# A change to a kernel

A Trainium2 kernel in raw Bass. Each change is traced through the code before it is run; then its result is given, and at the end why.

## The inputs

From the reference program:

~~~python
D_MODEL = 1024
BATCH = 1
SEQ = 512
DEPTH = 2
MIX_WIDTH = D_MODEL
MLA_HEADS = 8
MLA_NOPE_DIM = 64
MLA_ROPE_DIM = 32
MLA_V_DIM = 64
MLA_Q_LORA = 384
MLA_KV_LORA = 256
MLA_WIDTH = MLA_HEADS * MLA_V_DIM
ROPE_THETA = 10000.0
Q_BLOCK = 128
CONV_CH = MIX_WIDTH - MLA_WIDTH
CONV_GROUPS = 8
CONV_K = 31
IN_COLS = MLA_Q_LORA + MLA_KV_LORA + MLA_ROPE_DIM + 2 * CONV_CH
D_FF = 2816
FFN_CONV_K = 3
EPS = 1e-6
DEPTH_2 = 1
HEAD_DIM = 64
N_HEADS = D_MODEL // HEAD_DIM
NSA_HEADS = N_HEADS // 2
SWA_HEADS = N_HEADS - NSA_HEADS
NSA_KV = 2
NSA_GROUP = NSA_HEADS // NSA_KV
SWA_KV = 2
SWA_GROUP = SWA_HEADS // SWA_KV
MIX_WIDTH_2 = (NSA_HEADS + SWA_HEADS) * HEAD_DIM
SWA_WINDOW = 128
NSA_WINDOW = 512
CMP_LEN = 32
CMP_STRIDE = 16
CMP_HIDDEN = 256
SLC_BLOCK = 64
SLC_TOPK = 16
NSA_BRANCHES = 3
BAND_QBLOCK = 128
SLC_QCHUNK = 64
CONV_WIDTH = 3
RMS_EPS = 1e-6
NEG = -1e30
BIG = 1e9
IN_WIDTH = int(sum(IN_SIZES))
IN_SPLITS = [int(v) for v in np.cumsum(IN_SIZES)[:-1]]
def setup_inputs(seed=0):
    out = dict(first_inputs(seed))
    for name, value in second_inputs(seed + 1).items():
        if name != "x":
            out[name + "_2"] = value
    return out
def setup_inputs(seed=0):
    import zlib
    import numpy as np
    out = dict(_drawn_inputs(seed))
    spreads = {}
    factors = {'g_mix': 5.745,
     'g_q': 8.0,
     'g_kv': 8.0,
     'g_conv_ln': 4.236,
     'b_conv_ln': 3.011,
     'g_ffn': 3.615,
     'b_dw_ffn': 2.997,
     'swa_sinks_2': 5.153,
     'conv_b_2': 3.495,
     'b_dw_conv': 3.233}
    for name, (base, spread) in spreads.items():
        noise = np.random.default_rng([zlib.crc32(name.encode()), seed]).standard_normal(out[name].shape)
        drawn = base * np.exp(spread * noise) if base else spread * noise
        out[name] = __import__('jax').numpy.asarray(drawn.astype(out[name].dtype))
    for name, factor in factors.items():
        out[name] = (out[name] * factor).astype(out[name].dtype)
    return out
~~~

## The kernel

This version passes the check below. Parts that the changes do not touch are left out, as marked.

~~~python
import concourse.bass as bass
from concourse import mybir
from contextlib import ExitStack, contextmanager
import numpy as np
P = 128
D, SEQ, DEPTH = 1024, 512, 2
KD = D // P
NT = SEQ // P
EPS = 1e-6
H, NOPE, ROPE, VD = 8, 64, 32, 64
HQ = NOPE + ROPE
QL, KVL = 384, 256
KQ, KKV = QL // P, KVL // P
CCH = D - H * VD
KC = CCH // P
TAPS = 31
PAD = TAPS // 2
SCALE1 = HQ ** -0.5
FF = 2816
KF = FF // P
RAW = 4
SPL = 2
SLAB = 1024
S_IN = 0
S_UQ = S_IN + 2 * KC + KQ + KKV + 1
S_UKV = S_UQ + H // 2
S_O = S_UKV + 2
S_UP = S_O + KD
S_DN = S_UP + 2 * KF
DN_K = (6, 6, 5, 5)
SLABS = S_DN + 4 * KD
GROUPS = SLABS // RAW
assert SLABS % RAW == 0 and sum(DN_K) == KF
Q_CQ = KQ + 1
Q_CKV = Q_CQ + KKV + 1
Q_VAR = Q_CKV + KC + 1
Q_O = Q_VAR + KD
Q_DN = Q_O + KD + 1
IN_ORDER = [("a", 0), ("g", 0), ("a", 1), ("g", 1), ("c", 0), ("c", 1), ("c", 2), ("c", 3), ("c", 4),
            ("a", 2), ("g", 2), ("a", 3), ("g", 3), ("r", 0)]
I_CQ, I_CKV = 7, 9
O_ORDER = (6, 7, 0, 1, 2, 3, 4, 5)
C_GMIX, C_GFFN, C_GQ, C_GKV, C_BCONV, C_GLN, C_BLN, C_BFFN, C_W0 = 0, 8, 16, 19, 21, 25, 29, 33, 77
C_CONV = 128
TAPS_ALONE = 8
def tap_order():
    left = {c: 0 for c in range(KC)}
    order = [(0, k) for k in range(TAPS_ALONE)]
    left[0] = TAPS_ALONE
    for c in range(1, KC):
        while left[c - 1] < TAPS:
            order += [(c - 1, left[c - 1]), (c, left[c])]
            left[c - 1], left[c] = left[c - 1] + 1, left[c] + 1
    return order + [(KC - 1, k) for k in range(left[KC - 1], TAPS)]
TAP_ORDER = tap_order()
C_W1, C_W2 = 256, 300
LCOLS = 384
C2 = LCOLS * DEPTH
H2, HD2, KV2 = 8, 64, 2
CL, CS, CHID = 32, 16, 256
NC = (SEQ - CL) // CS + 1
# ... lines 62 to 64 left out
ROPED = [("kc", 0, 512), ("ks", 0, 768), ("kw", 0, 1024), ("kx", 0, 1816)] + \
    [("qn", j, j * P) for j in range(4)] + [("qx", j, 1304 + j * P) for j in range(4)]
T_ORDER = [("vc", 0, 640)] + ROPED
NG = 3 * H2
VG_COLS = ((0, 896, 128), (128, 1152, 128 + NG), (256 + NG, 1944, 128))
VG, VG_K = 384 + NG, 2
S2_V = len(T_ORDER)
S2_CMP = S2_V + KD // VG_K
JS = CL // 2
S2_O = S2_CMP + 2 * JS // 4
S2_UP = S2_O + KD
S2_DN = S2_UP + 2 * KF
G2 = DEPTH * GROUPS
SC_CMP, SC_SLC, SC_WIN, SC_SWA = range(4)
PAIRS = H2 // 2
UNITS = [(b, c, t) for c in range(PAIRS) for t in range(NT) for b in (SC_SLC, SC_WIN)] + \
    [(SC_SWA, c, t) for c in range(PAIRS) for t in range(NT)]
U_NSA = 2 * PAIRS * NT
def keys_of(b, t):
    return (max(0, t - 1), min(2, t + 1)) if b == SC_SWA else (0, t + 1)
HALVES = [0]
for _b, _c, _t in UNITS:
    HALVES.append(HALVES[-1] + (keys_of(_b, _t)[1] + 1) // 2)
K_EYE, K_SWAP, K_DIAG, K_PREV, K_CMP, K_ROWV, K_INVF, K_TURN, K_SIGN, K_COS, K_SIN = (
    0, 128, 256, 384, 512, 512 + NT * NC, 637, 638, 639, 640, 1152)
KCOLS = 1664
class Tally:
    def __init__(self, sem, before, per):
        self.sem, self.before, self.per = sem, before, per
    def at(self, layer, n):
        return layer * self.per + (n + self.before)
class Link:
    def __init__(self, eng, sem):
        self.eng, self.sem, self.base, self.n, self.total = eng, sem, 0, 0, 0
    def __call__(self, ins):
        self.n += 1
        self.total += 1
        ins.then_inc(self.sem, 1)
        self.eng.wait_ge(self.sem, self.base + self.n)
    @contextmanager
    def loop(self, trips, per):
        outer, before = self.base + self.n, self.total
        with self.eng.Fori(0, trips) as i:
            self.base, self.n = i * per + outer, 0
            yield i
            assert self.total - before == per, (self.total - before, per)
        self.base, self.n, self.total = outer + trips * per, 0, before + trips * per
def build(nc, A, out):
    f32, f32r, bf16, i32 = mybir.dt.float32, mybir.dt.float32r, mybir.dt.bfloat16, mybir.dt.int32
    ALU, ACT, AX = mybir.AluOpType, mybir.ActivationFunctionType, mybir.AxisListType
    ctx = ExitStack()
    with ctx:
        def sb(name, shape, dt=f32):
            return ctx.enter_context(nc.sbuf_tensor(name, shape, dt))
        def sem(name):
            return ctx.enter_context(nc.semaphore(name))
        x = sb("x", [P, KD, SEQ])
        H_HI = -(-nc.sbuf_base // 32) * 32
# ... lines 123 to 129 left out
        lc = sb("lc", [P, LCOLS])
        ones = sb("ones", [P, P])
        epsc = sb("epsc", [P, 1])
        r_in = sb("r_in", [P, NT])
# ... lines 134 to 149 left out
        coef = sb("coef", [P, 2 * H2])
        eye = const[:, K_EYE:K_EYE + P]
        ARENA = 88 * 1024
        A0 = -(-nc.sbuf_base // 32) * 32
        sb("arena", [P, ARENA // 4 + 8])
        def at(name, shape, off, dt=f32):
            n = int(np.prod(shape[1:])) * 4
            assert off + n <= ARENA, (name, off + n)
            return nc.alloc_sbuf_tensor_at(name, shape, dt, offset=A0 + off)
        KB = 1024
        x_in = at("x_in", [P, NT, D], 0)
        rows = at("rows", [P, 9, P], 16 * KB)
        pos_i = at("pos_i", [P, SEQ], 24 * KB, i32)
        ang = at("ang", [P, SEQ], 26 * KB)
        turns = at("turns", [P, SEQ], 28 * KB)
        sq_in = at("sq_in", [P, D], 30 * KB)
        spread = at("spread", [P, NT, P], 34 * KB)
        xsq = at("xsq", [P, 4, SEQ], 54 * KB)
        craw = at("craw", [P, KQ + KKV, SEQ], 0)
        y = at("y", [P, NT, H * VD], 0)
        c_hi = at("c_hi", [P, KQ + KKV, SEQ], 10 * KB, f32r)
        c_lo = at("c_lo", [P, KQ + KKV, SEQ], 20 * KB, f32r)
        pr = at("pr", [P, 3, SEQ], 10 * KB)
        pt = at("pt", [P, 2, SEQ], 20 * KB)
        qT = at("qT", [P, H, SEQ], 30 * KB)
        kT = at("kT", [P, H, SEQ], 46 * KB)
        vN = at("vN", [P, NT, H * VD], 62 * KB)
        yq = at("yq", [P, KC, 2, SEQ], 30 * KB, f32r)
        uq = at("uq", [P, KC, 2, SEQ], 46 * KB, f32r)
        u_pad = at("u_pad", [P, KC, SEQ + 2 * PAD], 70 * KB)
        cacc = at("cacc", [P, KC, SEQ], 79 * KB)
        a_hi = at("a_hi", [P, KF, SEQ], 0, f32r)
        a_lo = at("a_lo", [P, KF, SEQ], 44 * KB, f32r)
        qn = at("qn", [P, 4, SEQ], 0)
        qx = at("qx", [P, 4, SEQ], 8 * KB)
        k2 = {n: at(f"k2_{n}", [P, KV2, SEQ], (16 + 4 * i) * KB) for i, n in enumerate(("ks", "kw", "kx"))}
        kc_rot = at("kc_rot", [P, SEQ], 28 * KB)
# ... lines 187 to 207 left out
        bank = [ctx.enter_context(nc.psum_tensor(f"bank{i}", [P, SEQ], f32)) for i in range(8)]
        STAT = bank[7]
        C_B, CT_B = ((bank[4], bank[5]), (bank[2], bank[3])), (bank[6], bank[7])
        S2_B = ((bank[0], bank[1]), (bank[2], bank[3]))
        S_B, T_B, O_B, Y_B = (bank[4], bank[5]), (bank[6], bank[0]), (bank[1], bank[2]), bank[3]
        OUT_B = ((0, 1), (2, 3), (4, 6), (0, 1))
        OUT_T = ((1, 4), (2, 5), (3, 6), (7, 8))
        UQ_B, K_B, V_B = ((0, 1), (2, 3), (4, 5), (0, 6)), (4, 2), (0, 1, 3, 6)
        raw_ready = [sem(f"raw_ready{i}") for i in range(RAW)]
        def tally(name, before=0, per=0):
            return Tally(sem(name), before, per)
        hi_ready = tally("hi_ready", 0, SLABS)
        lo_ready = tally("lo_ready", RAW, SLABS)
        slab_used = tally("slab_used", 0, SLABS)
        loaded = [sem(f"loaded{i}") for i in range(3)]
        rows_ready = [sem(f"rows_ready{i}") for i in range(DEPTH + 1)]
        in_done = tally("in_done")
        spread_done = tally("spread_done")
        xsq_done, xsq_used = tally("xsq_done"), tally("xsq_used")
        setup_t = tally("setup_t")
        cols_done = tally("cols_done")
        trig_arg, trig_sin, trig_done = tally("trig_arg"), tally("trig_sin"), tally("trig_done")
        fixed = tally("fixed")
        fixed_p = tally("fixed_p")
        x_done = tally("x_done", KD, 2 * KD)
        ssq_done = tally("ssq_done", 0, Q_DN)
        stat_done = tally("stat_done", 0, 6)
        rstd_done = tally("rstd_done", 0, 5)
        xs_done = tally("xs_done", 0, KD)
        lc_done = tally("lc_done", 0, 1)
        op_f = tally("op_f", 0, KD + KQ + KKV)
        op_hi = tally("op_hi", 0, 2 * KD + KQ + KKV)
        op_lo = tally("op_lo", 0, 2 * KD + KQ + KKV)
        sig_done = tally("sig_done", 0, KC)
        u_done = tally("u_done", 0, KC)
        c_copy = tally("c_copy", 0, KQ + KKV)
        kr_done, kr_spread = tally("kr_done", 0, 1), tally("kr_spread", 0, 2)
        qn_done = tally("qn_done", 0, H)
        qr_done = tally("qr_done", 0, H)
        kp_done = tally("kp_done", 0, H // 2 - 1)
        vp_done = tally("vp_done", 0, NT - 1)
        k_done = tally("k_done", 0, H)
        v_done = tally("v_done", 0, NT)
        ukv_ready = [sem(f"ukv_ready{i}") for i in range(2)]
        o_even = tally("o_even", 0, KD // 2)
        tap_done = tally("tap_done", 0, KC * TAPS)
        ST = H * NT
# ... lines 255 to 264 left out
        y_lo = tally("y_lo", 0, KC)
        cen_done = tally("cen_done", 0, KC)
        ln_done = tally("ln_done", 0, KC)
        u_f = tally("u_f", 0, KC)
# ... lines 269 to 298 left out
        def kview(ap):
            return ap.rearrange("l (k p) n -> p (l k) n", p=P)
        d_in, d_uq, d_ukv, d_o, d_up, d_dn = (kview(A[n]) for n in ("w_in", "w_uq", "w_ukv", "w_o", "w_up", "w_down"))
        d_in2, d_out2, d_up2, d_dn2 = (kview(A[n]) for n in ("w_in_2", "w_out_2", "w_up_2", "w_down_2"))
        def rows_of(ap):
            return ap.rearrange("(r c) -> r c", c=P)
        ROWS = [[] for _ in range(DEPTH + 1)]
        def put(c, src):
            assert c % P + src.shape[0] <= P
            ROWS[c // LCOLS].append((rows[c % P:c % P + src.shape[0], c // P, :], src))
# ... lines 309 to 323 left out
        JOINED = (S_IN + IN_ORDER.index(("c", 0)), S_O + 5)
        def slot(n0, k, n):
            return raw[:, n0 % RAW, 0:k * n].rearrange("p (k n) -> p k n", k=k)
        def parts(n0, k, n):
            return tuple(w[:, n0 % SPL, 0:k * n].rearrange("p (k n) -> p k n", k=k) for w in (w_hi, w_lo))
# ... lines 329 to 350 left out
        def _(sp):
            def load(g, n0, dst, src):
                if n0 not in JOINED or isinstance(g, int):
                    sp.wait_ge(lo_ready.sem, g * RAW + (n0 + (n0 + 1 in JOINED and not isinstance(g, int)) - RAW + 1 + lo_ready.before))
                sp.dma_start(dst, src).then_inc(raw_ready[n0 % RAW], 16)
            def load_up(g, s0, i, src, k0):
                for s in range(4):
                    load(g, s0 + s, slot(s0 + s, KD, P),
                         src[:, bass.ds(k0, KD), bass.ds(i * (2 * P) + (s // 2 * P + s % 2 * FF), P)])
            def load_down(g, s0, i, src, k0):
                for s in range(8):
                    load(g, s0 + s, slot(s0 + s, DN_K[s % 4], P),
                         src[:, bass.ds(k0 + sum(DN_K[:s % 4]), DN_K[s % 4]), bass.ds(i * (2 * P) + s // 4 * P, P)])
# ... lines 364 to 397 left out
            for i in range(KD // VG_K):
# ... lines 399 to 401 left out
                for o, c, n in more:
                    sp.dma_start(to[:, :, o:o + n], of[:, :, c:c + n]).then_inc(vg_ready[(S2_V + i) % RAW], 16)
            sp.wait_ge(x_done.sem, x_done.at(DEPTH, 0))
            for dst, t in ((w2k[:, :, 0:HD2], 0), (w2k[:, :, HD2:], 0), (w2v[:, :, :], 1)):
                sp.dma_start(dst, A["cmp_w2_2"][0, t].rearrange("(m p) n -> p m n", p=P)).then_inc(w2_ready, 16)
# ... lines 407 to 422 left out
        def _(pe):
            mm = nc.tensor.matmul
            def mm3(o, w, m, start, stop):
                (wh, wl), (mh, ml) = w, m
                mm(o, wh, mh, start=start, stop=False)
                mm(o, wh, ml, start=False, stop=False)
                return mm(o, wl, mh, start=False, stop=stop)
            def slab_ready(g, n0):
                pe.wait_ge(lo_ready.sem, g * RAW + (n0 + 1 + lo_ready.before))
            def sums(L, n_ready, n_free):
                pe.wait_ge(ssq_done.sem, ssq_done.at(L, n_ready - 1))
                if n_free is not None:
                    pe.wait_ge(rstd_done.sem, rstd_done.at(L, n_free))
                mm(STAT[:, :], ones[:, :], ssq[:, :], start=True, stop=False)
                pe.wait_ge(ssq_done.sem, ssq_done.at(L, n_ready))
                mm(STAT[:, :], ones[:, :], sq[:, :], start=False, stop=True).then_inc(stat_done.sem, 1)
            def sums_ring(n_free, use):
                pe.wait_ge(rstd_done.sem, rstd_done.at(N, n_free))
                for c in range(KD):
                    pe.wait_ge(xsq_done.sem, use * KD + c + 1)
                    last = mm(STAT[:, :], ones[:, :], xsq[:, c % 4, :], start=c == 0, stop=c == KD - 1)
                    last.then_inc(xsq_used.sem if c < KD - 1 else stat_done.sem, 1)
            def turn_rows(b):
                pe.wait_ge(rows_ready[b], 16 * len(ROWS[b]))
                for q in range(3):
                    last = nc.tensor.transpose(bank[4 + b][:, q * P:(q + 1) * P], rows[:, 3 * b + q, :], eye)
                last.then_inc(setup_t.sem, 1)
# ... lines 450 to 459 left out
            pe.wait_ge(spread_done.sem, 1)
            mm(STAT[:, :], ones[:, :], spread[:, :, :].rearrange("p t n -> p (t n)"), start=True, stop=True).then_inc(stat_done.sem, 1)
            for b in range(1, DEPTH + 1):
                turn_rows(b)
            def up_slab(g, L, i, s, s0, order, k0, between=None):
                slab_ready(g, s0 + s)
                pe.wait_ge(z_done.sem, z_done.at(L, i * 4 + (s - 3)))
                w = parts(s0 + s, KD, P)
                for n, k in enumerate(order):
                    if k0 is not None:
                        pe.wait_ge(op_lo.sem, op_lo.at(L, k0 + n + 1))
                    last = mm3(bank[s][:, :], (w[0][:, k, :], w[1][:, k, :]), (h_hi[:, k, :], h_lo[:, k, :]),
                               n == 0, n == KD - 1)
                last.then_inc(slab_used.sem, 1)
            def up(g, L, i, s0, order):
                for s in range(4):
                    up_slab(g, L, i, s, s0, order, None)
            def down(g, L, i, s0, xn, behind=None):
                for s in range(8):
                    m = s // 4
# ... lines 480 to 491 left out
            with pe.Fori(0, DEPTH) as L:
                g = L * GROUPS
                for i, (kind, j) in enumerate(IN_ORDER):
# ... lines 495 to 510 left out
                    if i == I_CKV:
                        sums(L, Q_CKV, 2)
                pe.wait_ge(c_copy.sem, c_copy.at(L, KQ + KKV))
                for j in range(H // 2):
                    slab_ready(g, S_UQ + j)
# ... lines 516 to 527 left out
                    last.then_inc(slab_used.sem, 1)
                pe.wait_ge(op_lo.sem, op_lo.at(L, KD + KQ + KKV))
                slab_ready(g, S_UKV)
                w = parts(S_UKV, KKV, H * NOPE)
# ... lines 532 to 540 left out
                def scores(s):
                    h, t = divmod(s, NT)
                    if s == 0:
                        pe.wait_ge(qr_done.sem, qr_done.at(L, 6))
                        pe.wait_ge(k_done.sem, k_done.at(L, H - 2))
                    if s >= 2:
                        pe.wait_ge(e_done.sem, e_done.at(L, s - 1))
                    if t == 0 and h in (1, H // 2):
                        pe.wait_ge(kr_spread.sem, kr_spread.at(L, 1 + h // (H // 2)))
                    mm(S_B[s % 2][:, :], qT[0:HQ, h, t * P:(t + 1) * P], kT[0:HQ, h, :],
                       start=True, stop=True).then_inc(s_done.sem, 1)
# ... lines 552 to 564 left out
                def turn(s):
                    pe.wait_ge(e_done.sem, e_done.at(L, s + 1))
                    if s == 0:
                        pe.wait_ge(v_done.sem, v_done.at(L, NT))
                    if s >= 2:
                        pe.wait_ge(pt_done.sem, pt_done.at(L, s - 1))
                    for k in range(NT):
                        last = nc.tensor.transpose(T_B[s % 2][:, k * P:(k + 1) * P], pr[:, s % 3, k * P:(k + 1) * P], eye)
                    last.then_inc(t_done.sem, 1)
                def values(s):
                    h = s // NT
                    pe.wait_ge(pt_done.sem, pt_done.at(L, s + 1))
                    if s == 1:
                        pe.wait_ge(k_done.sem, k_done.at(L, H))
                    if s >= 2:
                        pe.wait_ge(y_done.sem, y_done.at(L, s - 1))
                    for k in range(NT):
                        last = mm(O_B[s % 2][:, 0:VD], pt[:, s % 2, k * P:(k + 1) * P], vN[:, k, h * VD:(h + 1) * VD],
                                  start=k == 0, stop=k == NT - 1)
                    last.then_inc(o_done.sem, 1)
                def y_chunk(c):
                    pe.wait_ge(y_done.sem, y_done.at(L, 2 * NT * (c + 1)))
                    if c >= 1:
                        pe.wait_ge(y_lo.sem, y_lo.at(L, c))
                    for t in range(NT):
                        last = nc.tensor.transpose(Y_B[:, t * P:(t + 1) * P], y[:, t, c * P:(c + 1) * P], eye)
                    last.then_inc(yt_done.sem, 1)
# ... lines 592 to 600 left out
                def wo(m, z, k0, k1):
                    n0 = S_O + 4 * z + (m // 2 if z == 0 else O_ORDER.index(m) // 2)
                    w = parts(n0, KC, 2 * P)
                    for k in range(k0, k1):
                        kk = KC * z + k
                        last = mm3(bank[m][:, :], [p[:, k, m % 2 * P:(m % 2 + 1) * P] for p in w],
                                   [(uq if z else yq)[:, k, x, :] for x in range(2)], kk == 0, kk == KD - 1)
                    return last
                slab_ready(g, S_O)
                pe.wait_ge(y_lo.sem, y_lo.at(L, KC - 1))
                for m in range(2):
                    wo(m, 0, 0, KC - 1)
                pe.wait_ge(y_lo.sem, y_lo.at(L, KC))
                for m in range(2):
                    last = wo(m, 0, KC - 1, KC)
                last.then_inc(slab_used.sem, 1)
                pe.wait_ge(tap_done.sem, tap_done.at(L, KC * TAPS))
                pe.wait_ge(rstd_done.sem, rstd_done.at(L, 3))
                for c in range(KC):
                    last = mm(STAT[:, :], ones[:, :], cacc[:, c, :], start=c == 0, stop=c == KC - 1)
                last.then_inc(stat_done.sem, 1)
                for m in range(2, KD - 2):
                    if m % 2 == 0:
                        slab_ready(g, S_O + m // 2)
                    last = wo(m, 0, 0, KC)
                    if m % 2 == 1:
                        last.then_inc(slab_used.sem, 1)
                pe.wait_ge(cen_done.sem, cen_done.at(L, KC))
                sums(L, Q_VAR, None)
                slab_ready(g, S_O + 3)
                wo(KD - 2, 0, 0, KC)
                pe.wait_ge(rstd_done.sem, rstd_done.at(L, 4))
                wo(KD - 1, 0, 0, KC).then_inc(slab_used.sem, 1)
                for i, m in enumerate(O_ORDER):
                    if i % 2 == 0:
                        slab_ready(g, S_O + 4 + i // 2)
                    for k in range(KC):
                        if i == 0:
                            pe.wait_ge(u_lo.sem, u_lo.at(L, k + 1))
                        last = wo(m, 1, k, k + 1)
                    last.then_inc(o_even.sem if i % 2 == 0 else slab_used.sem, 1)
                up_slab(g, L, 0, 0, S_UP, O_ORDER, KD + KQ + KKV)
                pe.wait_ge(ssq_done.sem, ssq_done.at(L, Q_O))
                pe.wait_ge(rstd_done.sem, rstd_done.at(L, 4))
                mm(STAT[:, :], ones[:, :], ssq[:, :], start=True, stop=False)
                pe.wait_ge(xs_done.sem, xs_done.at(L, KD))
                mm(STAT[:, :], ones[:, :], tz[:, (KD - 1) % 4, :], start=False, stop=True).then_inc(stat_done.sem, 1)
                for s in range(1, 4):
                    up_slab(g, L, 0, s, S_UP, O_ORDER, None)
                with pe.Fori(1, KF // 2) as i:
                    up(g + i, L, i, S_UP, O_ORDER)
                with pe.Fori(0, KD // 2) as i:
                    down(g + i * 2, L, i, S_DN, KD)
                sums(L, Q_DN, None)
            N = DEPTH
            sums_ring(1, 0)
            def swap_halves(r):
                pe.wait_ge(rc_done.sem, r + 2)
                if r >= 2:
                    pe.wait_ge(rope_done.sem, r - 1)
                mm(bank[4 + r % 2][:, :], const[:, K_SWAP:K_SWAP + P], tz[:, r % 2, :], start=True, stop=True)\
                    .then_inc(sw_done.sem, 1)
            for i in range(len(T_ORDER)):
# ... lines 664 to 686 left out
            def cmp_hidden(t):
                pe.wait_ge(xe_l.sem, t + 1)
                for q in range(JS // 4):
                    n0 = S2_CMP + t * (JS // 4) + q
                    slab_ready(G2, n0)
                    w = parts(n0, 4, CHID)
                    for jj in range(4):
                        j = 4 * q + jj
                        last = mm3(bank[6 + t][:, 0:CHID], [z[:, t, j:j + 2, :].rearrange("p a c -> p (a c)") for z in (xe_hi, xe_lo)],
                                   [z[:, jj, :] for z in w], j == 0, j == JS - 1)
                    last.then_inc(slab_used.sem, 1)
            def cmp_turn(t):
                pe.wait_ge(hidc_done.sem, t + 1)
                for m in range(2):
                    last = nc.tensor.transpose(bank[2 + t][:, m * 64:m * 64 + 2 * NC], hidc[0:2 * NC, t, m * P:(m + 1) * P],
                                               const[0:2 * NC, K_EYE:K_EYE + 2 * NC])
                last.then_inc(hid_t.sem, 1)
# ... lines 704 to 721 left out
            def half(h):
                return slice(h % 2 * HD2, (h % 2 + 1) * HD2)
            def cmp_scores(t):
                pe.wait_ge(kv_done.sem, 2)
                if t >= 2:
                    pe.wait_ge(cs_sub.sem, t - 1)
                for h in range(H2):
                    v = h // (H2 // KV2)
                    last = mm(C_B[t % 2][h % 2][:, h // 2 * NC:(h // 2 + 1) * NC], qn[half(h), h // 2, t * P:(t + 1) * P],
                              kcT[half(h), v * NC:(v + 1) * NC], start=True, stop=True)
                last.then_inc(cs_mm.sem, 1)
            def cmp_turned(t):
                pe.wait_ge(coef_done.sem, t + 1)
                if t >= 1:
                    pe.wait_ge(ct_done.sem, 2 * t)
                for h in range(H2):
                    last = nc.tensor.transpose(CT_B[h // 4][0:NC, h % 4 * P:(h % 4 + 1) * P],
                                               cs[:, t % 2, h * NC:(h + 1) * NC], eye)
                    if h % 4 == 3:
                        last.then_inc(ct_mm.sem, 1)
# ... lines 742 to 809 left out
            def out_part(m, k0, k1):
                w = parts(S2_O + m, KD, P)
                for k in range(k0, k1):
                    if m == 0:
                        pe.wait_ge(op_lo.sem, op_lo.at(N, KD + k + 1))
                    last = mm3(bank[m % 2][:, :], (w[0][:, k, :], w[1][:, k, :]), (h_hi[:, k, :], h_lo[:, k, :]),
                               k == 0, k == KD - 1)
                return last
# ... lines 818 to 833 left out
            for k in range(KD):
                pe.wait_ge(xsq_done.sem, KD + k + 1)
                last = mm(STAT[:, :], ones[:, :], xsq[:, k % 4, :], start=k == 0, stop=k == KD - 1)
                last.then_inc(xsq_used.sem if k < KD - 1 else stat_done.sem, 1)
                pe.wait_ge(op_lo.sem, op_lo.at(N, 2 * KD + k + 1))
                for s in range(2):
# ... lines 840 to 849 left out
            def turn_x(n):
                t, b = divmod(n, 2)
                if n >= 4:
                    pe.wait_ge(xt_done.sem, n - 3)
                for c in range(4):
                    last = nc.tensor.transpose(bank[n % 4][:, c * P:(c + 1) * P], x[:, 4 * b + c, t * P:(t + 1) * P], eye)
                last.then_inc(xt_t.sem, 1)
# ... lines 857 to 860 left out
            def turn_mix(t, c):
                return nc.tensor.transpose(bank[OUT_B[t][c // 4]][:, c % 4 * P:(c % 4 + 1) * P], mixg[:, c, t * P:(t + 1) * P], eye)
            pe.wait_ge(mixg_done.sem, KD - 1)
            def turn_ahead(t):
                for c in range(KD - 1):
                    last = turn_mix(t, c)
                    if c == 3:
                        last.then_inc(out_t.sem, 1)
# ... lines 869 to 888 left out
        def _(act):
            A_ = nc.scalar.activation
            link = Link(act, act_link)
            act.wait_ge(fixed_p.sem, 1)
            for dst, src in ROWS[0]:
                act.dma_start(dst, src).then_inc(rows_ready[0], 16)
            def split(L, g, n0):
                act.wait_ge(raw_ready[n0 % RAW], (g + (n0 // RAW + 1)) * 16)
                if isinstance(g, int) and g == G2 and S2_V <= n0 < S2_CMP:
                    act.wait_ge(vg_ready[n0 % RAW], 16 * (len(VG_COLS) - 1))
                if not isinstance(g, int) and S_UKV <= n0 < S_O:
                    act.wait_ge(ukv_ready[n0 - S_UKV], (L + 1) * 16)
                if n0 >= SPL:
                    act.wait_ge(slab_used.sem, g * RAW + (n0 - SPL + 1))
                for dst, src in split_aps(g, n0):
                    last = A_(dst(w_hi), src(raw), ACT.Copy)
                last.then_inc(hi_ready.sem, 1)
            def log_exp_table():
                nc.scalar.preload_act_table_set("natural_log_exp_and_others")
            def inv_root(L, n_stat, n, width, table=False):
                if table:
                    log_exp_table()
                act.wait_ge(stat_done.sem, stat_done.at(L, n_stat))
                link(A_(rstd[:, n % 2, :], STAT[:, :], ACT.Ln, bias=epsc[:, :], scale=1.0 / width))
                A_(rstd[:, n % 2, :], rstd[:, n % 2, :], ACT.Exp, scale=-0.5).then_inc(rstd_done.sem, 1)
            def op_high(L, n, dst, c):
                act.wait_ge(op_f.sem, op_f.at(L, n + 1))
                A_(dst, tz[:, c % 4, :], ACT.Copy).then_inc(op_hi.sem, 1)
            def gain_high(L, n_x, m, gain):
                act.wait_ge(x_done.sem, x_done.at(L, n_x))
                A_(h_hi[:, m, :], x[:, m, :], ACT.Copy, scale=gain).then_inc(op_hi.sem, 1)
            def col_rows(b, n_turn):
                act.wait_ge(setup_t.sem, n_turn)
                A_(cols[:, b * LCOLS:(b + 1) * LCOLS], bank[4 + b][:, 0:LCOLS], ACT.Copy).then_inc(cols_done.sem, 1)
# ... lines 923 to 929 left out
            for t in range(NT):
                if t >= 1:
                    act.wait_ge(in_done.sem, t)
                A_(sq_in[:, :], x_in[:, t, :], ACT.Square, accum_out=r_in[:, t:t + 1]).then_inc(in_done.sem, 1)
            act.wait_ge(in_done.sem, NT)
            link(A_(r_in[:, :], r_in[:, :], ACT.Ln, bias=epsc[:, :], scale=1.0 / D))
# ... lines 936 to 955 left out
            with link.loop(DEPTH, 5) as L:
# ... lines 957 to 959 left out
                for i, (kind, j) in enumerate(IN_ORDER):
# ... lines 961 to 963 left out
                    if kind == "g":
                        if j >= 2:
                            act.wait_ge(u_done.sem, u_done.at(L, j - 1))
                            act.wait_ge(op_lo.sem, op_lo.at(L, KD + KQ + (j - 2) * KKV))
                        A_(tz[:, j % 2, :], bank[i % 7][:, :], ACT.Sigmoid).then_inc(sig_done.sem, 1)
                        if j == KC - 1:
# ... lines 970 to 989 left out
                for i in range(H // 2):
# ... lines 991 to 994 left out
                    for e in range(2):
                        A_(kT[0:NOPE, 2 * i + e, :], bank[K_B[i % 2]][e * NOPE:(e + 1) * NOPE, :],
                           ACT.Copy).then_inc(k_done.sem, 1)
                split(L, g, S_UKV + SPL)
                act.wait_ge(kr_done.sem, kr_done.at(L, 1))
                def spread_rope(a, b):
                    A_(kT[64:96, a:b, :], kT[64:96, 0:1, :].to_broadcast([32, b - a, SEQ]), ACT.Copy).then_inc(kr_spread.sem, 1)
                def attend(s):
                    if s < ST:
                        act.wait_ge(nm_done.sem, nm_done.at(L, s + 1))
                        if s >= 3:
                            act.wait_ge(t_done.sem, t_done.at(L, s - 2))
                        if s >= 4:
                            act.wait_ge(r_done.sem, r_done.at(L, s - 3))
                        A_(pr[:, s % 3, :], S_B[s % 2][:, :], ACT.Exp, bias=nmax[:, s % 4:s % 4 + 1],
                           accum_out=rsum[:, s % 4:s % 4 + 1]).then_inc(e_done.sem, 1)
                    if s == 0:
                        spread_rope(1, H // 2)
                    if s == NT:
                        spread_rope(H // 2, H)
                    if 2 <= s <= ST + 1:
                        q = s - 2
                        act.wait_ge(t_done.sem, t_done.at(L, q + 1))
                        if q >= 2:
                            act.wait_ge(o_done.sem, o_done.at(L, q - 1))
                        A_(pt[:, q % 2, :], T_B[q % 2][:, :], ACT.Copy).then_inc(pt_done.sem, 1)
                    if s >= 2 * NT + 4 and (s - 4) % (2 * NT) == 0:
                        c = (s - 4) // (2 * NT) - 1
                        act.wait_ge(yt_done.sem, yt_done.at(L, c + 1))
                        A_(yq[:, c, 0, :], Y_B[:, :], ACT.Copy).then_inc(y_hi.sem, 1)
                attend(0)
                attend(1)
                for t in range(NT):
                    if t < NT - 1:
                        act.wait_ge(vp_done.sem, vp_done.at(L, t + 1))
                    else:
                        act.wait_ge(slab_used.sem, g * RAW + (S_UKV + 2))
                    A_(vN[:, t, :], bank[V_B[t]][:, :], ACT.Copy).then_inc(v_done.sem, 1)
                split(L, g, S_UKV + 1 + SPL)
                for s in range(2, ST + 5):
                    attend(s)
                for i in range(3):
                    split(L, g, S_O + i + SPL)
                inv_root(L, 5, 1, CCH)
                nc.scalar.preload_act_table(ACT.Silu)
                for c in range(KC):
                    act.wait_ge(ln_done.sem, ln_done.at(L, c + 1))
                    A_(tz[:, c, :], cacc[:, c, :], ACT.Silu, bias=lc[:, C_BLN + c:C_BLN + c + 1]).then_inc(u_f.sem, 1)
                for c in range(KC):
                    act.wait_ge(u_f.sem, u_f.at(L, c + 1))
                    A_(uq[:, c, 0, :], tz[:, c, :], ACT.Copy).then_inc(u_hi.sem, 1)
                split(L, g, S_O + 3 + SPL)
                for i, m in enumerate(O_ORDER):
                    if i % 2 == 1:
                        split(L, g, S_O + 4 + i // 2 + SPL)
                    gain_high(L, i + 1, m, lc[:, C_GFFN + m:C_GFFN + m + 1])
                    if i == 0:
                        act.wait_ge(u_lo.sem, u_lo.at(L, KC))
                    if i >= 4:
                        act.wait_ge(ssq_done.sem, ssq_done.at(L, Q_O - KD + i - 2))
                    A_(tz[:, i % 4, :], x[:, m, :], ACT.Square).then_inc(xs_done.sem, 1)
                inv_root(L, 6, 0, D, table=True)
                nc.scalar.preload_act_table(ACT.Silu)
                with act.Fori(0, KF // 2) as i:
                    up(g + i, L, i, S_UP, lambda ch: lc[:, bass.ds(ch + C_W1, 1)],
                       lambda ch: lc[:, bass.ds(ch + C_BFFN, 1)], ACT.Silu)
                with act.Fori(0, KD // 2) as i:
                    for s in range(8):
                        split(L, g + i * 2, S_DN + s + SPL)
                A_(lc[:, :], cols[:, bass.ds((L + 1) * LCOLS, LCOLS)], ACT.Copy).then_inc(lc_done.sem, 1)
                inv_root(L, 7, 0, D, table=True)
            N = DEPTH
            def squares_ring(nx, use, gains=None):
                for c in range(KD):
                    act.wait_ge(x_done.sem, x_done.at(N, nx + c + 1))
                    if c >= 4:
                        act.wait_ge(xsq_used.sem, use * (KD - 1) + c - 3)
                    A_(xsq[:, c % 4, :], x[:, c, :], ACT.Square).then_inc(xsq_done.sem, 1)
                    if gains is not None:
                        gain_high(N, nx + c + 1, c, cols[:, gains + c:gains + c + 1])
            squares_ring(0, 0)
# ... lines 1076 to 1078 left out
            def step2(n0):
                split(N, G2, n0 + SPL)
                act.wait_ge(slab_used.sem, G2 * RAW + n0 + 1)
# ... lines 1082 to 1172 left out
            act.wait_ge(x_done.sem, x_done.at(N, 3 * KD))
            A_(tz[:, 3, :], zr[:, 1, :], ACT.Square).then_inc(last_sq.sem, 1)
            act.wait_ge(col_stat.sem, 1)
            link(A_(r_in[:, :], STAT[:, 0:NT], ACT.Ln, bias=epsc[:, :], scale=1.0 / D))
            A_(r_in[:, :], r_in[:, :], ACT.Exp, scale=-0.5).then_inc(col_root.sem, 1)
        @block.vector
        def _(dve):
            v = nc.vector
            link = Link(dve, dve_link)
            def col(c):
                return lc[:, c:c + 1]
            def split(g, n0):
                dve.wait_ge(hi_ready.sem, g * RAW + (n0 + 1))
                for dst, src in split_aps(g, n0):
                    last = v.tensor_tensor(dst(w_lo), src(raw), dst(w_hi).bitcast(f32), ALU.subtract)
                last.then_inc(lo_ready.sem, 1)
            def op_gen(L, n0, count, src, gcol, rn, hi, lo, before=None):
                for c in range(count + 1):
                    if c < count:
# ... lines 1192 to 1226 left out
            link(v.tensor_scalar(ang[:, :], ang[:, :], turns[:, 0:1], 3.1415925, ALU.add, ALU.min))
            v.tensor_scalar(ang[:, :], ang[:, :], -3.1415925, None, ALU.max).then_inc(trig_arg.sem, 1)
            for c in range(KD):
                dve.wait_ge(setup_t.sem, 1 + c + 1)
# ... lines 1231 to 1236 left out
            dve.wait_ge(trig_sin.sem, 1)
            v.tensor_scalar(trig[:, :], trig[:, :], const[:, K_SIGN:K_SIGN + 1], None, ALU.mult).then_inc(trig_done.sem, 1)
            dve.wait_ge(trig_done.sem, 1)
            dve.wait_ge(stat_done.sem, 1)
            v.tensor_copy(rstd[:, 0, :], STAT[:, :]).then_inc(rstd_done.sem, 1)
            def up(g, L, i, s0, shifts, tap, n_root):
                for j in range(2):
# ... lines 1244 to 1278 left out
            with link.loop(DEPTH, 1 + H // 2 + 2 * KF) as L:
# ... lines 1280 to 1335 left out
                def attend(s):
                    if s < ST:
                        dve.wait_ge(s_done.sem, s_done.at(L, s + 1))
                        if s >= 4:
                            dve.wait_ge(e_done.sem, e_done.at(L, s - 3))
                        v.tensor_reduce(nmax[:, s % 4:s % 4 + 1], S_B[s % 2][:, :], AX.X, ALU.max, negate=True).then_inc(nm_done.sem, 1)
                    if 1 <= s <= ST:
                        q = s - 1
                        dve.wait_ge(e_done.sem, e_done.at(L, q + 1))
                        if q >= 4:
                            dve.wait_ge(y_done.sem, y_done.at(L, q - 3))
                        v.reciprocal(rinv[:, q % 4:q % 4 + 1], rsum[:, q % 4:q % 4 + 1]).then_inc(r_done.sem, 1)
                    if 4 <= s < ST + 4:
                        q = s - 4
                        h, t = divmod(q, NT)
                        dve.wait_ge(o_done.sem, o_done.at(L, q + 1))
                        dve.wait_ge(r_done.sem, r_done.at(L, q + 1))
                        v.tensor_scalar(y[:, t, h * VD:(h + 1) * VD], O_B[q % 2][:, 0:VD], rinv[:, q % 4:q % 4 + 1], None,
                                        ALU.mult).then_inc(y_done.sem, 1)
                    if s >= 2 * NT + 5 and (s - 5) % (2 * NT) == 0:
                        c = (s - 5) // (2 * NT) - 1
                        dve.wait_ge(y_hi.sem, y_hi.at(L, c + 1))
                        v.tensor_tensor(yq[:, c, 1, :], Y_B[:, :], yq[:, c, 0, :].bitcast(f32), ALU.subtract).then_inc(y_lo.sem, 1)
# ... lines 1359 to 1367 left out
                dve.wait_ge(tap_done.sem, tap_done.at(L, KC * TAPS))
                dve.wait_ge(stat_done.sem, stat_done.at(L, 4))
                for c in range(KC):
                    v.scalar_tensor_tensor(cacc[:, c, :], STAT[:, :], -1.0 / CCH, cacc[:, c, :], ALU.mult, ALU.add).then_inc(cen_done.sem, 1)
                for i in range(1, 3):
                    split(g, S_O + i + SPL)
                dve.wait_ge(cen_done.sem, cen_done.at(L, KC))
                dve.wait_ge(rstd_done.sem, rstd_done.at(L, 4))
                for c in range(KC):
# ... lines 1377 to 1383 left out
                def low(i):
                    n = KD + KQ + KKV + i
                    dve.wait_ge(op_hi.sem, op_hi.at(L, n + 1))
                    m = O_ORDER[i]
                    v.scalar_tensor_tensor(h_lo[:, m, :], x[:, m, :], col(C_GFFN + m), h_hi[:, m, :].bitcast(f32),
                                           ALU.mult, ALU.subtract).then_inc(op_lo.sem, 1)
                for i, m in enumerate(O_ORDER):
                    if i % 2 == 0:
                        dve.wait_ge(o_even.sem, o_even.at(L, i // 2 + 1))
                    else:
                        dve.wait_ge(slab_used.sem, g * RAW + (S_O + 4 + i // 2 + 1))
                    v.tensor_tensor(x[:, m, :], bank[m][:, :], x[:, m, :], ALU.add).then_inc(x_done.sem, 1)
                    if i >= 1:
# ... lines 1397 to 1410 left out
            N = DEPTH
# ... lines 1412 to 1432 left out
            def blocks_low(t):
                dve.wait_ge(xe_h.sem, t + 1)
                v.tensor_tensor(xe_lo[:, t, :, :], xe[:, t, :, :], xe_hi[:, t, :, :].bitcast(f32), ALU.subtract)\
                    .then_inc(xe_l.sem, 1)
# ... lines 1437 to 1479 left out
            def cmp_back(t):
                e = slice(t % 2 * H2, (t % 2 + 1) * H2)
                dve.wait_ge(cs_exp.sem, t + 1)
                link(v.tensor_reduce(csum[:, e], cs[:, t % 2, :].rearrange("p (h c) -> p h c", h=H2), AX.X, ALU.add))
                link(v.reciprocal(csum[:, e], csum[:, e]))
                gate = gates[:, t * NG:(t + 1) * NG].rearrange("p (h b) -> p b h", b=3)[:, 0, :]
                link(v.tensor_tensor(coef[:, e], csum[:, e], gate, ALU.mult))
                if t == 0:
                    link(v.tensor_scalar(coef[:, e], coef[:, e], const[:, K_ROWV:K_ROWV + 1], None, ALU.mult))
                sc = cs[:, t % 2, :].rearrange("p (h c) -> p h c", h=H2)
                v.tensor_tensor(sc, sc, coef[:, e].rearrange("p (h o) -> p h o", o=1).to_broadcast([P, H2, NC]),
                                ALU.mult).then_inc(coef_done.sem, 1)
# ... lines 1492 to 1497 left out
            def evict(c):
                if c < PAIRS:
                    last_unit, src, dst = 2 * NT * (c + 1) - 1, bank[6 + c % 2], yn[:, c, :]
                else:
                    last_unit, src, dst = U_NSA + NT * (c - PAIRS + 1) - 1, bank[6], yw[:, c - PAIRS, :]
                dve.wait_ge(o_done.sem, o_done.at(N, last_unit + 1))
                v.tensor_copy(dst, src[:, :]).then_inc(y_done.sem, 1)
            def op_first(n, src, gcol, rn, slot):
                v.scalar_tensor_tensor(tz[:, slot, :], src, cols[:, gcol:gcol + 1], rstd[:, rn, :],
                                       ALU.mult, ALU.mult).then_inc(op_f.sem, 1)
            def op_low(n, c, slot):
                dve.wait_ge(op_hi.sem, op_hi.at(N, n + 1))
                v.tensor_tensor(h_lo[:, c, :], tz[:, slot, :], h_hi[:, c, :].bitcast(f32), ALU.subtract).then_inc(op_lo.sem, 1)
            for s in range(len(UNITS) + 4):
# ... lines 1512 to 1522 left out
                if 1 <= s <= len(UNITS):
# ... lines 1524 to 1533 left out
                    for e in range(2):
                        o = pr2[:, u % 3, e, 0:n]
                        v.tensor_scalar(o, o, rinv[:, st + e:st + e + 1], None, ALU.mult).then_inc(r_done.sem, 1)
                c = s - (U_NSA + 7)
                if 0 <= c <= PAIRS:
# ... lines 1539 to 1566 left out
            with link.loop(KF // 2, 4) as i:
                up(i + G2, N, i, S2_UP, (-2, -1), lambda n, ch: cols[:, bass.ds(ch + (C2_W0, C2_W1)[n], 1)], 6)
            with dve.Fori(0, KD // 2 - 1) as i:
                down2(i * 2 + G2, i, 8)
            down2(G2 + KD - 2, KD // 2 - 1, 8 - SPL)
# ... lines 1572 to 1578 left out
        def _(pool):
            p = nc.gpsimd
            link = Link(pool, pool_link)
            p.memset(rows[:, :, :], 0.0).then_inc(fixed_p.sem, 1)
            def zero(L, stat):
                if stat is not None:
                    pool.wait_ge(stat_done.sem, stat_done.at(L, stat))
                one = ones[:, 0:1].to_broadcast([P, SEQ])
                p.tensor_tensor(ssq[:, :], one, one, ALU.subtract).then_inc(ssq_done.sem, 1)
            def square(chunk, n):
                pool.wait_ge(ssq_done.sem, n)
                link(p.tensor_tensor(sq[:, :], chunk, chunk, ALU.mult))
                p.tensor_tensor(ssq[:, :], ssq[:, :], sq[:, :], ALU.add).then_inc(ssq_done.sem, 1)
            def square_last(chunk, n):
                pool.wait_ge(ssq_done.sem, n)
                p.tensor_tensor(sq[:, :], chunk, chunk, ALU.mult).then_inc(ssq_done.sem, 1)
            def squares(L, n0, count, chunk, ready, stat):
                zero(L, stat)
                for c in range(count):
                    ready(c)
                    (square if c < count - 1 else square_last)(chunk(c), ssq_done.at(L, n0 + c))
            def squares_down(L, chunk, stat, n0, nx, last):
                zero(L, stat)
                with link.loop(KD // 2 - 1, 2) as i:
                    for m in range(2):
                        pool.wait_ge(x_done.sem, x_done.at(L, i * 2 + (nx + m + 1)))
                        square(chunk(i, m), ssq_done.at(L, i * 2 + (n0 + m)))
                for c in range(KD - 2, KD - (not last)):
                    pool.wait_ge(x_done.sem, x_done.at(L, nx + c + 1))
                    (square if c < KD - 1 else square_last)(chunk(KD // 2 - 1, c % 2), ssq_done.at(L, n0 + c))
            pool.wait_ge(fixed.sem, 1)
            with link.loop(DEPTH, KQ + KKV + KC + KD - 4) as L:
                squares(L, Q_CQ - KQ, KQ, lambda c: craw[:, c, :], lambda c: pool.wait_ge(c_copy.sem, c_copy.at(L, c + 1)), 1)
                squares(L, Q_CKV - KKV, KKV, lambda c: craw[:, KQ + c, :],
                        lambda c: pool.wait_ge(c_copy.sem, c_copy.at(L, KQ + c + 1)), 2)
                squares(L, Q_VAR - KC, KC, lambda c: cacc[:, c, :],
                        lambda c: pool.wait_ge(cen_done.sem, cen_done.at(L, c + 1)), 3)
                zero(L, 5)
                for c in range(KD - 1):
                    pool.wait_ge(xs_done.sem, xs_done.at(L, c + 1))
                    pool.wait_ge(ssq_done.sem, ssq_done.at(L, Q_O - KD + c + 1))
                    p.tensor_tensor(ssq[:, :], ssq[:, :], tz[:, c % 4, :], ALU.add).then_inc(ssq_done.sem, 1)
                squares_down(L, lambda i, m: x[:, bass.ds(i * 2 + m, 1), :].rearrange("p a n -> p (a n)"), 6, Q_DN - KD, KD, True)
            N = DEPTH
            squares(N, 1, PAIRS, lambda c: yn[:, c, :], lambda c: pool.wait_ge(y_done.sem, y_done.at(N, c + 1)), 1)
            squares(N, PAIRS + 2, PAIRS, lambda c: yw[:, c, :],
                    lambda c: pool.wait_ge(y_done.sem, y_done.at(N, PAIRS + c + 1)), 3)
            n_mix = 2 * (PAIRS + 1)
            squares(N, n_mix + 1, KD, lambda c: mix[:, c, :], lambda c: pool.wait_ge(mix_done.sem, c + 1), 4)
            squares_down(N, lambda i, m: zr[:, m, :], 5, n_mix + KD + 2, 2 * KD, False)
_INS = ["x", "positions", "g_mix", "w_in", "g_q", "w_uq", "g_kv", "w_ukv", "w_dw_conv", "b_dw_conv", "g_conv_ln",
        "b_conv_ln", "w_o", "g_ffn", "w_up", "w_dw_ffn", "b_dw_ffn", "w_down", "g_final", "w_in_2", "w_out_2",
        "attn_pre_norm_2", "attn_post_norm_2", "nsa_out_norm_2", "swa_out_norm_2", "cmp_pos_2", "cmp_w1_2",
        "cmp_w2_2", "swa_sinks_2", "ffn_pre_norm_2", "ffn_post_norm_2", "w_up_2", "conv_w_2", "conv_b_2",
        "w_down_2"]
def constants():
# ... lines 1635 to 1637 left out
    k[r, K_SWAP + (r // HD2) * HD2 + (r + HD2 // 2) % HD2] = 1
    k[:, K_DIAG:K_DIAG + P] = np.where(r[None, :] > r[:, None], -1e30, 0)
    k[:, K_PREV:K_PREV + P] = np.where(r[None, :] <= r[:, None], -1e30, 0)
    ends = np.arange(NC) * CS + CL - 1
    for t in range(NT):
        k[:, K_CMP + t * NC:K_CMP + (t + 1) * NC] = np.where(ends[None, :] <= t * P + r[:, None], 0, -1e30)
    k[:, K_ROWV] = r >= CL - 1
    i = np.arange(ROPE // 2, dtype=np.float32)
    inv = (1.0 / (np.float32(10000.0) ** (i * 2 / np.float32(ROPE)))).astype(np.float32)
    k[:, K_INVF] = np.tile(inv, 8)
# ... lines 1648 to 1653 left out
    a = np.arange(SEQ, dtype=np.float32)[None, :] * np.tile(inv, P // half)[:, None]
# ... lines 1655 to 1657 left out
def kernel(**inputs):
    import concourse.bacc as bacc
    from concourse.bass_utils import run_bass_kernel_spmd
    nc = bacc.Bacc("TRN2", target_bir_lowering=False, num_devices=1)
    arrays = {n: np.ascontiguousarray(inputs[n]) for n in _INS}
    arrays["consts"] = constants()
    aps = {n: nc.dram_tensor(f"in_{n}", a.shape, mybir.dt.from_np(a.dtype), kind="ExternalInput").ap()
           for n, a in arrays.items()}
    out = nc.dram_tensor("out", (1, SEQ, D), mybir.dt.float32, kind="ExternalOutput").ap()
    build(nc, aps, out)
    r = run_bass_kernel_spmd(nc, [{f"in_{n}": a for n, a in arrays.items()}], core_ids=[0])
    return r.results[0]["out"]
~~~

## The check

Each version is built for the chip and then run in the instruction-level simulator with its race detector on. The run must end, and the outputs must be finite and agree with the reference within bounds. A version can fail by a data race, a semaphore race, a deadlock, NaN or inf, wrong values, a read of memory that it has not written, or a refusal by the build. The simulator fills memory that was never written with NaN and refuses most reads of bytes that still belong to an earlier tile.

## Change 1, to the kernel above

~~~diff
--- before.py
+++ after.py
@@ -33,7 +33,7 @@
 assert SLABS % RAW == 0 and sum(DN_K) == KF
 Q_CQ = KQ + 1
 Q_CKV = Q_CQ + KKV + 1
-Q_VAR = Q_CKV + KC + 1
+Q_VAR = Q_CKV
 Q_O = Q_VAR + KD
 Q_DN = Q_O + KD + 1
 IN_ORDER = [("a", 0), ("g", 0), ("a", 1), ("g", 1), ("c", 0), ("c", 1), ("c", 2), ("c", 3), ("c", 4),
@@ -165,6 +165,7 @@
         sq_in = at("sq_in", [P, D], 30 * KB)
         spread = at("spread", [P, NT, P], 34 * KB)
         xsq = at("xsq", [P, 4, SEQ], 54 * KB)
+        csq = at("csq", [P, 4, SEQ], 54 * KB)
         craw = at("craw", [P, KQ + KKV, SEQ], 0)
         y = at("y", [P, NT, H * VD], 0)
         c_hi = at("c_hi", [P, KQ + KKV, SEQ], 10 * KB, f32r)
@@ -233,6 +234,7 @@
         ssq_done = tally("ssq_done", 0, Q_DN)
         stat_done = tally("stat_done", 0, 6)
         rstd_done = tally("rstd_done", 0, 5)
+        vsq_done = tally("vsq_done", 0, KC)
         xs_done = tally("xs_done", 0, KD)
         lc_done = tally("lc_done", 0, 1)
         op_f = tally("op_f", 0, KD + KQ + KKV)
@@ -626,7 +628,10 @@
                     if m % 2 == 1:
                         last.then_inc(slab_used.sem, 1)
                 pe.wait_ge(cen_done.sem, cen_done.at(L, KC))
-                sums(L, Q_VAR, None)
+                for c in range(KC):
+                    pe.wait_ge(vsq_done.sem, vsq_done.at(L, c + 1))
+                    last = mm(STAT[:, :], ones[:, :], csq[:, c, :], start=c == 0, stop=c == KC - 1)
+                last.then_inc(stat_done.sem, 1)
                 slab_ready(g, S_O + 3)
                 wo(KD - 2, 0, 0, KC)
                 pe.wait_ge(rstd_done.sem, rstd_done.at(L, 4))
@@ -1033,7 +1038,11 @@
                 split(L, g, S_UKV + 1 + SPL)
                 for s in range(2, ST + 5):
                     attend(s)
-                for i in range(3):
+                split(L, g, S_O + SPL)
+                for c in range(KC):
+                    act.wait_ge(cen_done.sem, cen_done.at(L, c + 1))
+                    A_(csq[:, c, :], cacc[:, c, :], ACT.Square).then_inc(vsq_done.sem, 1)
+                for i in range(1, 3):
                     split(L, g, S_O + i + SPL)
                 inv_root(L, 5, 1, CCH)
                 nc.scalar.preload_act_table(ACT.Silu)
@@ -1607,12 +1616,10 @@
                     pool.wait_ge(x_done.sem, x_done.at(L, nx + c + 1))
                     (square if c < KD - 1 else square_last)(chunk(KD // 2 - 1, c % 2), ssq_done.at(L, n0 + c))
             pool.wait_ge(fixed.sem, 1)
-            with link.loop(DEPTH, KQ + KKV + KC + KD - 4) as L:
+            with link.loop(DEPTH, KQ + KKV + KD - 3) as L:
                 squares(L, Q_CQ - KQ, KQ, lambda c: craw[:, c, :], lambda c: pool.wait_ge(c_copy.sem, c_copy.at(L, c + 1)), 1)
                 squares(L, Q_CKV - KKV, KKV, lambda c: craw[:, KQ + c, :],
                         lambda c: pool.wait_ge(c_copy.sem, c_copy.at(L, KQ + c + 1)), 2)
-                squares(L, Q_VAR - KC, KC, lambda c: cacc[:, c, :],
-                        lambda c: pool.wait_ge(cen_done.sem, cen_done.at(L, c + 1)), 3)
                 zero(L, 5)
                 for c in range(KD - 1):
                     pool.wait_ge(xs_done.sem, xs_done.at(L, c + 1))
~~~

### Trace

1. The hunks in order:
   - `Q_VAR = Q_CKV` shifts `Q_O` and `Q_DN`, and so the period of `ssq_done`.
   - `csq` is a new arena name, `[P, 4, SEQ]` f32 at 54 KB.
   - `vsq_done` is a new tally with period KC.
   - PE: `sums(L, Q_VAR, None)` becomes four `ones` x `csq` matmuls into `STAT` (bank 7), with one `stat_done` increment.
   - ACT: the three splits are cut into one, then four Square activations from `cacc` into `csq`, then the other two.
   - Pool: the variance `squares` is dropped, and the link count becomes `KQ + KKV + KD - 3`.

2. Numbering of `ssq_done`. KQ=3 and KKV=2 give Q_CQ=4, Q_CKV=7, Q_VAR=7, Q_O=15, Q_DN=24. Pool increments in one trip: zero plus 3 squares reach 4; zero plus 2 reach 7; `zero(L, 5)` reaches 8; seven adds reach 15; zero of `squares_down` reaches 16; eight squares reach 24. The period equals Q_DN=24, so the count holds.
   - The first add waits `Q_O - KD + c + 1` = 8, the zero. The last (c=6) waits 14 and makes 15.
   - `squares_down` has n0 = Q_DN - KD = 16, so its first square waits 16 and its last waits 23.
   - ACT at i=4 waits `Q_O - KD + i - 2` = 9, the add that consumed `tz` slot 0. At i=7 it waits 12, the add of slot 3. Both match the slots being overwritten.
   - Layer 1 begins at 24. The final part uses `at(N, n)` = 48 + n, which agrees with two trips.

3. Link count on Pool. `square` links once and `square_last` does not. KQ gives 2, KKV gives 1, the nested loop gives 3 trips of 2, and the tail c=6 gives 1. That is 10, and 3+2+8-3 = 10. The assertion in `loop` is satisfied; the old 13 had three more from the removed block.

4. Waits on other engines that left with the Pool block: `stat_done` 3 before its zero, and `cen_done` before each chunk. Could `zero(L, 5)` overwrite `ssq` while PE still reads it for the CKV sum? It waits `stat_done.at(L, 5)`, a later PE matmul's increment. The Trainium skill's tensor engine page says matmuls complete in program order, so the read behind stat 3 is over. Increment 8 also follows increment 7: PE waited on 7 in `sums(L, Q_CKV, 2)` before it reached stat 5. The next Pool write of `sq` comes after stat 6, later still. Nothing else that is printed relied on the dropped waits.

5. `stat_done` numbering. The setup gives 1; trip 0 gives CQ 2, CKV 3, mean 4, variance 5, FFN 6, down 7. The new code increments once, after the last of four matmuls, so the variance is still number 5. `inv_root(L, 5, 1, CCH)` reads the full sum. `rstd_done` is untouched.

6. Bank 7. The mean goes into `STAT` (stat 4), and DVE reads it in four `scalar_tensor_tensor` instructions, each with a `cen_done` increment. PE has `pe.wait_ge(cen_done.sem, cen_done.at(L, KC))` before the `csq` matmul with `start=True`. ACT's Ln reads `STAT` after stat 5, and PE waits `rstd_done.at(L, 4)` before `wo(KD - 1, ...)`, hence before the next use of `STAT`. The group c=0..3 has start only at 0 and stop at 3, with no other matmul to bank 7 inside it. The bank is never shared at one time.

7. Bytes of `csq`: 4 x 512 x 4 = 8192, from 54 KB to 62 KB. Within the attention half this covers `kT` heads 4 to 7 (46..62 KB) and `uq` chunks 2 and 3. `vN` begins at 62 KB, `yq` ends at 46 KB, `u_pad` starts at 70 KB and `cacc` at 79 KB, so none of these is touched. The bound of 88 KB holds.

8. Are the reads of `kT` finished when ACT writes `csq`? ACT first ran `attend(31)`, which waits `nm_done` 32; DVE issued that after `s_done` 32, the increment on the last scores matmul, which is the last reader. Both ACT's copies into `kT` and the scores that read them precede this chain. In layer 1, partitions 96..127 of this range last belonged to `a_lo`; PE's layer 0 down matmuls precede the scores in order, and DVE's earlier work precedes its `nm_done` increments on its FIFO queue. The write lands on dead bytes.

9. Is `uq` written too soon over `csq`? Its high halves are ACT copies after `inv_root(L, 5, ...)`, which waits for the last `csq` matmul through stat 5. The DVE lines that write the low halves are not printed in full; `u_lo` must depend on the high half, since it subtracts from it, but those exact lines are in 1377-1383. The high-half order is certain. The unprinted lines were not altered, and DVE waits `rstd_done.at(L, 4)` ahead of them, which already implies stat 5. That closes the low halves as well.

10. `cacc` as an ACT input. The centring write of chunk c carries `cen_done`, and ACT waits `cen_done.at(L, c + 1)` before it squares chunk c. The next writer of `cacc` is the normalisation on DVE, after `rstd_done` 4; ACT issues that increment after stat 5, and PE reached stat 5 only through `vsq_done` 4. No overwrite can pass the reads.

11. `vsq_done` has one incrementer, ACT: 1..4 in layer 0, 5..8 in layer 1. PE waits c+1, then 4+c+1. Each `csq` chunk is written before its read, and the layer 1 writes follow the layer 0 reads through stat 5. Each wait has one possible set of increments.

12. Deadlock around the moved wait. ACT now blocks on `cen_done` before splitting S_O+3 and S_O+4. DVE's centring needs `tap_done` and stat 4. PE issues stat 4 after `slab_ready(g, S_O)`, `y_lo` KC, `tap_done` and `rstd_done` 3. S_O and S_O+1 were split by ACT at `split(L, g, S_UKV + SPL)` and `split(L, g, S_UKV + 1 + SPL)`. `y_lo` needs `y_hi`, given inside `attend` up to s=36, also done. The first split, S_O+2, waits `slab_used` S_O+1, which PE gives after `wo` for m=0,1, before stat 4.

13. Is any later slab needed before `cen_done`? DVE's printed splits i=1,2 stand after its centring; its i=0 split is in a left-out line before it and needs only the high half of S_O+2, which ACT still makes first. PE's m=2..5 need S_O+1 and S_O+2, and come after stat 4. They release S_O+2 and S_O+3 in `slab_used`, exactly what ACT's splits i=1 and i=2 wait for. PE then waits for `vsq_done`, which ACT supplied before those splits. PE next wants S_O+3; DVE splits its low half after centring and after ACT's high half. No cycle forms. `conv` is partly left out, but ACT's new wait adds no work for it.

14. Legality and numbers. Square in SBUF, f32 to f32, is the form already used for `sq_in` and `xsq`. The Trainium skill's ScalarE page lists square among the tightest-budget functions but does not say which sets hold it; a compiler pass loads any missing set. The matmul operands `ones` and `csq` are both f32, `[P, P]` and `[P, 512]`, one bank. The sum over four chunks and partitions equals the old `ssq` plus `sq` sum, with scale 1/CCH unchanged. One further semaphore is needed; the total cannot be counted from the printed lines.

15. Weighing. No fault was found. The riskiest new access is ACT writing `csq` over `kT` heads 4 to 7, closed by `act.wait_ge(nm_done.sem, nm_done.at(L, s + 1))` at s=31 with DVE's wait on `s_done`. What remains open is an unprinted arena tensor live at 54..62 KB during the convolution. The forecast is a pass.

Verdict before the run: it passes the check (chance of passing: 90 in 100).

### Result

The version passed the check. It also gave the right result on a Trainium2 chip.

## Why change 1 passed

A near version failed with a data race:

~~~text
PsumBankConflict: PSUM bank conflict (core 0): PE WRITE(bank7) and the earlier DVE READ(bank7) both use PSUM bank 7, partitions 0-31, and nothing orders them: the earlier instruction is DVE instruction #352 and engine PE is only synchronized with DVE instructions through #349.
[cut]
~~~

From that version to this one:

~~~diff
--- before.py
+++ after.py
@@ -628,4 +628,5 @@
                     if m % 2 == 1:
                         last.then_inc(slab_used.sem, 1)
+                pe.wait_ge(cen_done.sem, cen_done.at(L, KC))
                 for c in range(KC):
                     pe.wait_ge(vsq_done.sem, vsq_done.at(L, c + 1))
~~~

The easiest place to break is bank 7. DVE reads the mean from `STAT` in four centring instructions, each incrementing `cen_done`, and PE then overwrites `STAT` with the `csq` sums. The new per-chunk wait does not cover this. `vsq_done` 1 follows only `cen_done.at(L, 1)`, because ACT squares chunk 0 as soon as that chunk is centred. The first matmul, with `start=c == 0`, could therefore write bank 7 while DVE still reads the mean for chunks 1 to 3.

The kept line `pe.wait_ge(cen_done.sem, cen_done.at(L, KC))` requires all four reads to be complete. The near version differs only by lacking it. Its message names PE WRITE(bank7) against DVE READ(bank7), instruction #352, with PE synchronized only through #349. That gap of three fits centring chunks 0 (#349) and 3 (#352); this mapping is likely, since the message does not print the source lines.

The deciding rule is in the message and in the Trainium skill's PSUM page: two engines must not use one bank and quadrant unordered. The page adds that a collision raises an error and can corrupt the reads; the near version on a chip is not run. After that wait, `vsq_done` orders each `csq` write before its read, and stat 5 orders ACT's Ln after the sum.

The trace in hindsight. The forecast was right. Step 6 decided it: it quotes the `cen_done` KC wait as standing before the `csq` matmul with `start=True`. The last step instead ranked the `csq` overlay on `kT` as the riskiest access; the near version failed at bank 7.

One number is false. Step 7 says "`kT` heads 4 to 7 (46..62 KB)"; at 2 KB a head from 46 KB, those heads lie at 54..62 KB, and 46..62 KB is all of `kT`. The conclusion stands.

Step 9 relied partly on unprinted lines for the low halves, and step 13 on an unprinted DVE split for i=0. The pass settles for these runs the doubts about the semaphore total and an unprinted arena tensor at 54..62 KB.

To carry over. When a sum over several chunks is fed by finer per-chunk semaphores and reuses a PSUM bank, check that PE waits for the last reader of the bank's old contents before the first matmul, since the first chunk's semaphore may cover only the first of those reads.
